# A change to a kernel

A Trainium2 kernel in raw Bass. Each change is traced through the code before it is run; then its result is given, and at the end why.

## The inputs

From the reference program:

~~~python
D_MODEL = 1024
BATCH = 1
SEQ = 2048
DEPTH = 1
DEC_BATCH = 1
DEC_SEQ = 32
PAST_LEN = 256
CHUNK = 64
D_CONV = D_MODEL // 2
D_LRU = D_MODEL - D_CONV
N_LRU_HEADS = 8
LRU_HEAD_DIM = D_LRU // N_LRU_HEADS
CONV_A_WIDTH = 3
CONV_B_WIDTH = 4
LRU_C = 8.0
N_GROUPS = 4
EXPERTS_PER_GROUP = 4
N_EXPERTS = N_GROUPS * EXPERTS_PER_GROUP
TOP_K_INNER = 2
D_EXPERT = D_MODEL // 4
D_IN_PROJ = 3 * D_CONV + 2 * D_LRU
ALPHA = (2.0 * DEPTH) ** 0.25
BETA = (8.0 * DEPTH) ** -0.25
LN_EPS = 1e-5
kernel_name = "hybrid_conv_rglru_hiermoe_stream_step"
_drawn_inputs = setup_inputs
def setup_inputs(seed: int = 0) -> dict:
    key = jax.random.key(seed)
    ks = jax.random.split(key, 24)
    f32 = jnp.float32
    nrm = lambda k, shp, s: jax.random.normal(k, shp, f32) * s
    L = DEPTH
    u = jax.random.uniform(ks[13], (L, D_LRU), f32, 0.9, 0.999)
    a_base = u ** (1.0 / LRU_C)
    return {
        "x_prompt": nrm(ks[0], (BATCH, SEQ, D_MODEL), 1.0),
        "x_sample": nrm(ks[1], (DEC_BATCH, DEC_SEQ, D_MODEL), 1.0),
        "state_conv_a": nrm(ks[2], (L, DEC_BATCH, CONV_A_WIDTH - 1, D_CONV), 1.0),
        "state_conv_b": nrm(ks[3], (L, DEC_BATCH, CONV_B_WIDTH - 1, D_LRU), 1.0),
        "state_lru_h": nrm(ks[4], (L, DEC_BATCH, D_LRU), 0.5),
        "ln1_g": 1.0 + nrm(ks[5], (L, D_MODEL), 0.02),
        "ln1_b": nrm(ks[6], (L, D_MODEL), 0.02),
        "w_in": nrm(ks[7], (L, D_MODEL, D_IN_PROJ), D_MODEL ** -0.5),
        "conv_a_w": nrm(ks[8], (L, CONV_A_WIDTH, D_CONV), CONV_A_WIDTH ** -0.5),
        "conv_b_w": nrm(ks[9], (L, CONV_B_WIDTH, D_LRU), CONV_B_WIDTH ** -0.5),
        "conv_b_bias": nrm(ks[10], (L, D_LRU), 0.02),
        "lru_wa": nrm(ks[11], (L, N_LRU_HEADS, LRU_HEAD_DIM, LRU_HEAD_DIM), LRU_HEAD_DIM ** -0.5),
        "lru_ba": nrm(ks[12], (L, D_LRU), 0.1),
        "lru_wx": nrm(ks[14], (L, N_LRU_HEADS, LRU_HEAD_DIM, LRU_HEAD_DIM), LRU_HEAD_DIM ** -0.5),
        "lru_bx": nrm(ks[15], (L, D_LRU), 0.1),
        "lru_lambda": jnp.log(a_base) - jnp.log1p(-a_base),
        "w_out": nrm(ks[16], (L, D_MODEL, D_MODEL), BETA * D_MODEL ** -0.5),
        "ln2_g": 1.0 + nrm(ks[17], (L, D_MODEL), 0.02),
        "ln2_b": nrm(ks[18], (L, D_MODEL), 0.02),
        "w_router_group": nrm(ks[19], (L, D_MODEL, N_GROUPS), D_MODEL ** -0.5),
        "w_router_expert": nrm(ks[20], (L, D_MODEL, N_EXPERTS), D_MODEL ** -0.5),
        "moe_w1": nrm(ks[21], (L, N_EXPERTS, D_MODEL, D_EXPERT), D_MODEL ** -0.5),
        "moe_w3": nrm(ks[22], (L, N_EXPERTS, D_MODEL, D_EXPERT), D_MODEL ** -0.5),
        "moe_w2": nrm(ks[23], (L, N_EXPERTS, D_EXPERT, D_MODEL), BETA * D_EXPERT ** -0.5),
    }
def setup_inputs(seed=0):
    import zlib
    import numpy as np
    out = dict(_drawn_inputs(seed))
    spreads = {}
    factors = {}
    for name, (base, spread) in spreads.items():
        noise = np.random.default_rng([zlib.crc32(name.encode()), seed]).standard_normal(out[name].shape)
        drawn = base * np.exp(spread * noise) if base else spread * noise
        out[name] = __import__('jax').numpy.asarray(drawn.astype(out[name].dtype))
    for name, factor in factors.items():
        out[name] = (out[name] * factor).astype(out[name].dtype)
    return out
~~~

## The kernel

This version passes the check below. Parts that the changes do not touch are left out, as marked.

~~~python
from contextlib import ExitStack
import concourse.bass as bass
from concourse import mybir
F32 = mybir.dt.float32
F32R = mybir.dt.float32r
I32 = mybir.dt.int32
ALU = mybir.AluOpType
ACT = mybir.ActivationFunctionType
AX = mybir.AxisListType
P = 128
D = 1024
KT = D // P
SEQ, DEC = 2048, 32
TOK = SEQ + DEC
CHUNK = 416
NCH = TOK // CHUNK
# ... lines 17 to 20 left out
GROUPS = 4
MT = 5
WP = MT + 1
XP = KT // 2
NT = -(-TOK // P)
TAIL = TOK - (NT - 1) * P
ROWS = NT * P
NG, NE_G, NE = 4, 4, 16
FE = 256
FT = FE // P
TOPK = 2
STEPS = (TOPK * TOK + NE * P) // P
NR = NG + NE
ALPHA = 2.0 ** 0.25
# ... lines 35 to 37 left out
XS = 4
FEWEST = -(-TOPK * TOK // P)
NRING = 8
# ... lines 41 to 47 stand in the diff
SA_P, SB_P, SA_S, SB_S, SH_P, SH_S, NST = 0, 2, 5, 7, 10, 11, 12
C_ID, C_TRI, C_ONE, C_IO = 0, P, 2 * P, 3 * P
C_DEC = 4 * P
# ... lines 51 to 53 left out
C_PAD = C_SEG + NT * NE
NCONST = C_PAD + 1
class Mixer:
    pass
def mixer(nc, ctx, x_t, w_in, w_lru, w_out, chan, y_scr, states, x_rows, wreg, x_raw, xs_scr, g_scr, o_scr):
    def sb(name, shape, dt=F32):
        return ctx.enter_context(nc.sbuf_tensor(name, shape, dt))
    def sem(name):
        return ctx.enter_context(nc.semaphore(name))
# ... lines 63 to 89 left out
    zero = x_raw[:].rearrange("p a b c -> p (a b c)")[:, 0:D]
# ... lines 91 to 143 left out
    s_zero, s_zo = sem("s_zero"), sem("s_zo")
# ... lines 145 to 185 left out
        early, late = range(XP // 2), range(XP // 2, XP)
# ... lines 187 to 203 left out
        stored = 16 * (GROUPS * (NCH + 1) - 2)
# ... lines 205 to 253 left out
    def mix_scalar(act):
# ... lines 255 to 341 left out
        def fill(q):
            act.wait_ge(s_zero, 1)
# ... lines 344 to 349 stand in the diff
            with act.Fori(0, NCH - 1) as c:
# ... lines 351 to 361 stand in the diff
    def mix_vector(dve):
        def split_w(j, i):
            raw, hi, lo = raw_piece(i)
            dve.wait_ge(s_whi, j * WP + (i + 1))
            dve.tensor_tensor(lo, raw, hi.bitcast(F32), ALU.subtract).then_inc(s_wlo, 1)
# ... lines 367 to 374 left out
        def split_x(c, n):
            dve.wait_ge(s_xhi, c * XP + (n + 1))
            at = bass.ds(c * CHUNK, CHUNK)
            dve.tensor_tensor(x_lo[:, 2 * n:2 * n + 2, at], x_raw[:, n % 2],
                              x_hi[:, 2 * n:2 * n + 2, at].bitcast(F32), ALU.subtract).then_inc(s_xlo, 1)
        def step(j, c, last, split):
# ... lines 381 to 399 left out
            for s, d, m in segs(last):
                ins = dve.tensor_tensor(u[:, 2 + d:2 + d + m], ps_va[:, s:s + m], ya[:, s:s + m], ALU.mult)
# ... lines 402 to 414 left out
            for s, d, m in segs(last):
                ins = dve.tensor_tensor(ya[:, d:d + m], ya[:, d:d + m], ps_b[:, s:s + m], ALU.mult)
# ... lines 417 to 542 left out
    mx = Mixer()
    mx.engines = (mix_sync, mix_gpsimd, mix_tensor, mix_scalar, mix_vector)
    mx.banks = (ps_vb_c, ps_va_b, ps_r_i, ps_g)
    mx.wo_hi, mx.wo_lo, mx.y_hi, mx.y_lo, mx.y_raw, mx.x1_t = wo_hi, wo_lo, y_hi, y_lo, y_raw, x1_t
    mx.ring, mx.squares, mx.wr, mx.ln_g, mx.ln_b = ring, squares, wr, ln_g, ln_b
    mx.s_yraw, mx.s_yhi, mx.s_ylo, mx.s_x = s_yraw, s_yhi, s_ylo, s_x
    mx.s_mm, mx.s_vb, mx.s_c, mx.s_u, mx.s_ya, mx.s_thi = s_mm, s_vb, s_c, s_u, s_ya, s_thi
    mx.s_wlo, mx.s_st_out, mx.s_zo, mx.s_gel = s_wlo, s_st_out, s_zo, s_gel
    return mx
class Router:
    def __init__(self, nc, ctx, logits, hot, place, small, xs_scr, g_scr, ring):
        def sb(name, shape, dt=F32):
            return ctx.enter_context(nc.sbuf_tensor(name, shape, dt))
        def sem(name):
            return ctx.enter_context(nc.semaphore(name))
# ... lines 558 to 561 left out
        self.big = sb("r_big", [P, 2, NG, NE_G])
        self.mx = sb("r_mx", [P, 2])
        self.both = sb("r_both", [P, 2, NE])
        self.rec = sb("r_rec", [P, 2, 2])
        self.slf = sb("r_slf", [P, 2, TOPK])
        self.run = sb("r_run", [P, NE])
        self.start = sb("r_start", [P, NE])
        self.hot, self.place = hot, place
# ... lines 570 to 577 left out
        self.count = 0
    def then(self, dve, ins):
        self.count += 1
        ins.then_inc(self.s_dve, 1)
        dve.wait_ge(self.s_dve, self.count)
    def assign(self, dve, n):
        t0, m = GROUPED[n]
        then = lambda ins: self.then(dve, ins)
# ... lines 586 to 588 left out
        mx, big, dif, m2 = self.mx[:, 0:m], self.big[:, 0:m], self.dif[:, 0:m, 0:NG], self.dif[:, 0:m, NG]
# ... lines 590 to 609 left out
        then(dve.scalar_tensor_tensor(out=e4b, in0=oh0, scalar=-1e30, in1=e4, op0=ALU.mult, op1=ALU.add))
# ... lines 611 to 636 left out
        then = lambda ins: self.then(dve, ins)
# ... lines 638 to 646 left out
        big = self.big[:, 0:m].rearrange("p t g e -> p t (g e)")
# ... lines 648 to 661 left out
        for t, rows, c in todo:
# ... lines 663 to 665 left out
        for t, rows, c in todo:
            pool.indirect_dma_start(self.g_scr, bass.IndirectOffsetOnAxis(self.sli[0:rows, t, c:c + 1], 0),
                                    self.wts[0:rows, t, c:c + 1], None).then_inc(self.s_gs, 16)
    def landed(self, n):
        return 16 * TOPK * sum(GROUPED[i][1] for i in range(n % 4, n + 1, 4))
def mix_project_phase(nc, x_t, w_in, w_lru, chan, y_scr, states, x_rows, w_out, w_router, ln, consts_in,
                      xs_scr, g_scr, o_scr, logits, small, wreg, x_raw, rt):
    with ExitStack() as ctx:
        mx = mixer(nc, ctx, x_t, w_in, w_lru, w_out, chan, y_scr, states, x_rows, wreg, x_raw, xs_scr, g_scr, o_scr)
# ... lines 675 to 677 left out
        def sb(name, shape, dt=F32):
            return ctx.enter_context(nc.sbuf_tensor(name, shape, dt))
        def sem(name):
            return ctx.enter_context(nc.semaphore(name))
        squares, wr, ring = mx.squares, mx.wr, mx.ring
        ident, before, ones = (squares[:, i] for i in range(3))
        wo_hi, wo_lo, y_hi, y_lo, y_raw, x1_t = mx.wo_hi, mx.wo_lo, mx.y_hi, mx.y_lo, mx.y_raw, mx.x1_t
        ln_g, ln_b = mx.ln_g, mx.ln_b
        stats = sb("stats", [P, 2, 2, 6])
        mv = sb("mv", [P, 2, 2])
        std = sb("std", [P, 2])
        rstd = sb("rstd", [P, 2])
# ... lines 690 to 701 left out
        s_bn, s_mv = sem("s_bn"), sem("s_mv")
        s_std, s_rstd = sem("s_std"), sem("s_rstd")
# ... lines 704 to 710 left out
        def _(pool):
            mix_gpsimd(pool)
            pool.wait_ge(mx.s_mm[MT - 1], STEPS_MIX - 1)
            pool.dma_start(squares, consts_in[:, C_ID:C_ID + 3 * P].rearrange("p (a n) -> p a n", n=P)).then_inc(s_c, 16)
            pool.dma_start(wr, w_router).then_inc(s_c, 16)
            pool.dma_start(small[:], consts_in[:, C_DEC:C_SEG]).then_inc(s_sm, 16)
            pool.dma_start(rt.start[:], consts_in[:, C_IO:C_IO + NE]).then_inc(s_sm, 16)
# ... lines 718 to 724 stand in the diff
        @block.sync
        def _(sp):
            mix_sync(sp)
            for t in range(2, NT):
# ... lines 729 to 734 left out
                if t < 4:
                    sp.wait_ge(mx.s_mm[NRING // 2 - 1], STEPS_MIX)
                if t >= NRING:
                    old = [n for n, (t0, m) in enumerate(GROUPED) if t0 <= t - NRING < t0 + m][0]
                    sp.wait_ge(rt.s_sc[old % 4], rt.landed(old))
                sp.dma_start(ring[t % NRING], x_rows[t * P:t * P + P, :]).then_inc(s_x[t % 4], 16)
            sp.wait_ge(mx.s_st_out, 16)
        @block.tensor
        def _(pe):
# ... lines 744 to 778 left out
            early, late = list(range(KT - 2)), list(range(KT - 2, KT))
# ... lines 780 to 796 left out
        def _(act):
            mix_scalar(act)
            for t in range(NT):
# ... lines 800 to 804 left out
                act.wait_ge(s_mv, t + 1)
                act.activation(std[:, par:par + 1], mv[:, par, 1:2], ACT.Sqrt, bias=eps[:]).then_inc(s_std, 1)
# ... lines 807 to 813 left out
        def _(dve):
# ... lines 815 to 818 left out
            mix_vector(dve)
            dve.wait_ge(s_sm, 32)
# ... lines 821 to 827 stand in the diff
                dve.wait_ge(s_x[t % 4], 16 * (t // 4) + 16)
                for f in range(2):
                    c = slice(f * 512, f * 512 + 512)
                    ins = dve.scalar_tensor_tensor(out=v[:, c], in0=v[:, c], scalar=ALPHA, in1=ps_m[par][:, c],
                                                   op0=ALU.mult, op1=ALU.add)
                ins.then_inc(s_s, 1)
                dve.wait_ge(s_s, t + 1)
                for f in range(2):
                    ins = dve.bn_stats(stats[:, par, f], v[:, f * 512:f * 512 + 512])
                ins.then_inc(s_bn, 1)
                dve.wait_ge(s_bn, t + 1)
                dve.bn_aggr(mv[:, par], stats[:, par]).then_inc(s_mv, 1)
# ... lines 840 to 845 left out
                dve.wait_ge(s_mv, t + 1)
# ... lines 847 to 862 left out
class ExpertWeights:
    def __init__(self, nc, ctx):
        def sb(name, shape, dt=F32):
            return ctx.enter_context(nc.sbuf_tensor(name, shape, dt))
        def sem(name):
            return ctx.enter_context(nc.semaphore(name))
        self.w13_raw = sb("w13_raw", [P, KT, 2 * FE])
# ... lines 870 to 875 left out
        self.s_13hi, self.s_13lo = sem("s_13hi"), sem("s_13lo")
# ... lines 877 to 885 left out
    def lo13(self, eng, n, at, halves=(0, 1)):
        for i in halves:
            eng.wait_ge(self.s_13hi, n * 2 + (i + 1))
            eng.tensor_tensor(self.half(self.w13_lo, at, i), self.raw_half(i),
                              self.half(self.w13_hi, at, i).bitcast(F32), ALU.subtract).then_inc(self.s_13lo, 1)
    def hi2(self, act, n, at):
        act.wait_ge(self.s_r2, n * 16 + 16)
        act.activation(self.w2_hi[:, at].rearrange("p o k n -> p (o k) n"), self.w2_raw[:], ACT.Copy).then_inc(self.s_2hi, 1)
    def lo2(self, eng, n, at):
        eng.wait_ge(self.s_2hi, n + 1)
# ... lines 896 to 898 left out
def moe_phase(nc, rt, xs_scr, g_scr, o_scr, fin_scr, y_out, w13, w2, ln, consts_in, wreg, x_raw):
    with ExitStack() as ctx:
        def sb(name, shape, dt=F32):
            return ctx.enter_context(nc.sbuf_tensor(name, shape, dt))
        def sem(name):
            return ctx.enter_context(nc.semaphore(name))
        ew = ExpertWeights(nc, ctx)
        w13_hi, w13_lo, w2_hi, w2_lo = ew.w13_hi, ew.w13_lo, ew.w2_hi, ew.w2_lo
        s_13lo, s_2lo = ew.s_13lo, ew.s_2lo
# ... lines 908 to 914 stand in the diff
        xt_lo = sb("xt_lo", [P, 2, KT, P], F32R)
        sil = sb("sil", [P, FE])
# ... lines 917 to 920 left out
        cnt, up, ntile, ecum, base, back, step_of, off, fix, thr = (ecol[:, i] for i in range(10))
        nti = sb("nti", [P, 2, NE], I32)
        past = sb("past", [P, NE - 1])
        sel = sb("sel", [P, 2, NE - 1])
# ... lines 925 to 940 stand in the diff
        fin = sb("fin", [P, NT, 3], I32)
        id_f = sb("id_f", [P, 2, 3], I32)
        stats = sb("stats2", [P, 2, 6])
        mv = sb("mv2", [P, 2, 2])
        std, rstd = sb("std2", [P, 2]), sb("rstd2", [P, 2])
# ... lines 946 to 949 left out
        ps_o = [ctx.enter_context(nc.psum_tensor(f"ps_o{i}", [P, 512], F32)) for i in range(2)]
        ps_c = ctx.enter_context(nc.psum_tensor("ps_cnt2", [P, 512], F32))
        s_con, s_vals, s_pp, s_plan = sem("s_con"), sem("s_vals"), sem("s_pp"), sem("s_plan")
# ... lines 953 to 957 left out
        s_o, s_ev, s_xr = sem("s_o"), sem("s_ev"), sem("s_xr")
        s_st = [sem(f"s_st{i}") for i in range(2)]
# ... lines 960 to 999 stand in the diff
            return isinstance(s, int) and s < n
        def slot(par, h):
            return bass.ds((h % 2) * 2 + par, 1)
# ... lines 1003 to 1005 left out
        def _(sp):
            def load(s, par):
# ... lines 1008 to 1012 left out
                sp.dma_start(xg[:, par], xs_scr[bass.ds(row, P), :]).then_inc(s_xg[par], 16)
                return row
            def load_gate(s, par, h, row):
                there, free = count(sp, h * 16), count(sp, s - (XS - 1))
                if not early(s, 2):
                    sp.wait_ge(s_g[par], there)
                if not early(s, XS):
                    sp.wait_ge(s_ev, free)
                sp.dma_start(gate[:, slot(par, h)], g_scr[bass.ds(row, P), :]).then_inc(s_g[par], 16)
            def store(s, par):
                sp.wait_ge(s_ev, s + 1)
                sp.dma_start(o_scr[bass.ds(s * P, P), :], out[:, par]).then_inc(s_st[par], 16)
# ... lines 1025 to 1028 left out
            def step(s, par, h, left, tiles):
                if left == 2:
                    row = load(s + 3, 1 - par)
                if not early(s, 1):
# ... lines 1033 to 1039 stand in the diff
                sp.wait_ge(rt.s_sc[n % 4], rt.landed(n))
            ahead = [load(s, s) for s in range(2)]
            sp.wait_ge(rt.s_gs, 16 * TOPK * NT)
# ... lines 1043 to 1045 left out
            last, _ = steps(sp, step, order)
            store(last, 1)
            more, every = count(sp, last * 8 + 24), count(sp, last * 8 + 8)
            sp.wait_ge(s_g[0], 16)
            sp.wait_ge(s_xg[0], more)
            sp.wait_ge(s_g[0], more)
# ... lines 1052 to 1054 left out
        def _(pool):
            def load(e, half=None):
                raw, src, done = (ew.w2_raw[:], w2, ew.s_r2) if half is None else (ew.raw_half(half), w13, ew.s_r13[half])
                at = slice(0, None) if half is None else slice(half * (KT // 2), (half + 1) * (KT // 2))
                src = src[e][:, at] if isinstance(e, int) else src[bass.ds(e, 1), :, at].rearrange("o p k n -> p (o k) n")
                pool.dma_start(raw, src).then_inc(done, 16)
            def weights(e):
                first, second, third = (count(pool, v) for v in (e * 2 - 1, e * 2, e))
                pool.wait_ge(s_13lo, 1)
                pool.wait_ge(s_13lo, first)
                load(e, 0)
                pool.wait_ge(s_13lo, 1)
                pool.wait_ge(s_13lo, second)
# ... lines 1068 to 1073 left out
            load(0)
            for n in (LAST - 1, LAST):
                rt.scatter(pool, n)
# ... lines 1077 to 1103 stand in the diff
                pool.wait_ge(s_fn, done)
# ... lines 1105 to 1137 stand in the diff
            def turn(s, par, h):
                pe.wait_ge(s_xg[par], h * 16 + 16)
                pe.wait_ge(s_xlo, s)
# ... lines 1141 to 1143 left out
            def output(s, expert):
                at = expert % 2
# ... lines 1146 to 1150 left out
                for k in range(FT):
                    for n, (x, w) in enumerate(((ht_hi, w2_hi), (ht_hi, w2_lo), (ht_lo, w2_hi))):
                        for f in range(2):
                            mm = pe.matmul(ps_o[f][:], x[:, k],
                                           w[:, bass.ds(at, 1), k, f * 512:f * 512 + 512].rearrange("p o n -> p (o n)"),
# ... lines 1156 to 1162 stand in the diff
                at = expert % 2
                if left:
                    turn(s + 1, 1 - par, h if par == 0 else h + 1)
                pe.wait_ge(s_xlo, s + 1)
                pe.wait_ge(s_13lo, expert * 2 + 2)
# ... lines 1168 to 1180 left out
            pe.wait_ge(s_con, 16)
            rt.counts(pe, LAST, ps_c, consts[:, C_TRI:C_TRI + P], consts[:, C_ONE:C_ONE + P])
            pe.wait_ge(s_vals, 1)
            pe.wait_ge(rt.s_read, LAST + 1)
            for i in range(4):
                mm = pe.matmul(ps_c[0:1, 128 + i * (PLAN + 1):128 + (i + 1) * (PLAN + 1)], vals[:, i:i + 1],
# ... lines 1187 to 1193 stand in the diff
                pe.matmul(ps_h[1][:, 0:P], consts[:, C_ID:C_ID + P], consts[:, C_ID:C_ID + P], start=True, stop=True)
            turn(0, 0, 0)
            last, _ = steps(pe, step)
            output(last, pe.value_load(plan[0:1, 0, bass.ds(last, 1)], min_val=0, max_val=NE - 1))
        @block.scalar
        def _(act):
# ... lines 1200 to 1206 left out
                act.activation(xt_hi[:, par], ps_x[:], ACT.Copy).then_inc(s_xhi, 1)
            def residual(s, par, h):
                act.wait_ge(s_xg[par], h * 16 + 16)
# ... lines 1210 to 1216 stand in the diff
                expert = act.value_load(plan[0:1, 0, bass.ds(s, 1)], min_val=0, max_val=NE - 1)
                split = act.value_load(plan[0:1, 2, bass.ds(s, 1)], min_val=0, max_val=1)
                at = bass.ds((expert + 1) % 2, 1)
                if not early(s, 1):
# ... lines 1221 to 1224 left out
                with act.If(split):
                    ew.hi13(act, expert + 1, at)
                act.wait_ge(s_h, s + 1)
# ... lines 1228 to 1234 stand in the diff
                    if not early(s, 1):
                        act.wait_ge(s_o, s)
                    ew.hi2(act, expert + 1, at)
# ... lines 1238 to 1240 left out
            ew.hi13(act, 0, first)
            ew.hi2(act, 0, first)
            x_hi(0, 0)
            residual(0, 0, 0)
# ... lines 1245 to 1251 stand in the diff
                rt.then(dve, ins)
            def h_lo(s):
# ... lines 1254 to 1258 left out
            def evict(s, par, h):
# ... lines 1260 to 1263 left out
                for f in range(2):
                    c = slice(f * 512, f * 512 + 512)
                    ins = dve.tensor_tensor(out[:, par, c], ps_o[f][:], flat(xr[:, slot(par, h), c]), ALU.add)
                ins.then_inc(s_ev, 1)
            def step(s, par, h, left, tiles):
                expert = dve.value_load(plan[0:1, 0, bass.ds(s, 1)], min_val=0, max_val=NE - 1)
                split = dve.value_load(plan[0:1, 2, bass.ds(s, 1)], min_val=0, max_val=1)
                at = bass.ds((expert + 1) % 2, 1)
                if not early(s, 1):
                    h_lo(s - 1)
                if left:
                    x_lo(s + 1, 1 - par)
# ... lines 1276 to 1284 stand in the diff
                dve.wait_ge(s_th, s)
                dve.wait_ge(s_g[par], h * 16 + 16)
                dve.scalar_tensor_tensor(out=hid[:], in0=sil[:], scalar=gate[:, slot(par, h)],
                                         in1=ps_h[par][:, FE:2 * FE], op0=ALU.mult, op1=ALU.mult).then_inc(s_hid, 1)
                with dve.If(split):
                    ew.lo13(dve, expert + 1, at, (1,))
                if not early(s, 1):
                    evict(s - 1, 1 - par, h - (1 - par))
# ... lines 1293 to 1328 stand in the diff
                then(dve.tensor_tensor(cnt, rt.run[:], rt.start[:], ALU.subtract))
                dve.tensor_scalar(back, cnt, float(-P), 0.0, ALU.add, ALU.max)
                then(dve.tensor_scalar(nti[:, 0], cnt, float(P - 1), None, ALU.add))
# ... lines 1332 to 1356 left out
                dve.tensor_copy(plan[:], ps_c[0:1, 128:128 + 4 * (PLAN + 1)].rearrange("p (a s) -> p a s", a=4)).then_inc(s_plan, 1)
            def slots():
                then(dve.tensor_tensor(base, ecum, ntile, ALU.subtract))
                then(dve.tensor_scalar(base, base, float(P), None, ALU.mult))
                then(dve.tensor_tensor(off, base, rt.start[:], ALU.subtract))
                then(dve.tensor_scalar(up, ntile, -1.0, float(P), ALU.add, ALU.mult))
# ... lines 1363 to 1380 stand in the diff
                dve.tensor_reduce(need[:], fcol[:, 2], AX.X, ALU.max).then_inc(s_need, 1)
                dve.wait_ge(s_need, 1)
# ... lines 1383 to 1393 stand in the diff
                then(dve.tensor_copy(tot2, ps_o[0][:, 0:NT * NE].rearrange("p (t e) -> p e t", e=NE)))
                then(dve.tensor_tensor_scan(line(inc2), consts[:, C_SEG:C_SEG + NT * NE], line(tot2), 0.0, ALU.mult, ALU.add))
# ... lines 1396 to 1407 stand in the diff
                then(dve.tensor_scalar(fcol[:, 1], fcol[:, 0], float(TAIL), float(P - TAIL), ALU.is_ge, ALU.mult))
                dve.scalar_tensor_tensor(out=fcol[:, 3], in0=tok1, scalar=float(-1 - (NT - 1) * P), in1=fcol[:, 2],
                                         op0=ALU.add, op1=ALU.mult)
                then(dve.tensor_tensor(fcol[:, 0], fcol[:, 0], fcol[:, 1], ALU.add))
# ... lines 1412 to 1418 left out
            dve.wait_ge(s_con, 16)
            plan_steps()
            later_experts()
# ... lines 1422 to 1442 stand in the diff
    g_scr = nc.dram_tensor("g_scr", (NE * CAP, 1), F32, kind="Internal").ap()
    o_scr = nc.dram_tensor("o_scr", (PLAN * P, D), F32, kind="Internal").ap()
    fin_scr = nc.dram_tensor("fin_scr", (ROWS, 3), I32, kind="Internal").ap()
    with ExitStack() as ctx:
        x_raw = ctx.enter_context(nc.sbuf_tensor("x_raw", [P, 2, 2, CHUNK], F32))
# ... lines 1448 to 1450 left out
        hot = late[:, 0:TOPK * NT * NE].rearrange("p (c t e) -> p c t e", c=TOPK, e=NE)
        place = late[:, TOPK * NT * NE:(TOPK + 1) * NT * NE].rearrange("p (t e) -> p t e", e=NE)
        small = ctx.enter_context(nc.sbuf_tensor("small", [P, NSMALL], F32))
        shape = [P, MT, KT, P]
        with ExitStack() as own:
            w_hi, w_lo = (own.enter_context(nc.sbuf_tensor(n, shape, F32R)) for n in ("w_hi", "w_lo"))
        w_hi_p, w_lo_p = (ctx.enter_context(nc.sbuf_tensor(n, shape, F32)) for n in ("w_hi_p", "w_lo_p"))
        wreg = w_hi, w_lo, w_hi_p, w_lo_p
        ring = [t[:, i].rearrange("p k n -> p (k n)") for t in (w_hi_p, w_lo_p) for i in range(NRING // 2)]
        rt = Router(nc, ctx, logits, hot, place, small, xs_scr, g_scr, ring)
# ... lines 1461 to 1508 left out
    rows = s.transpose(2, 1, 0).reshape(NST, GROUPS * P)
# ... lines 1510 to 1526 left out
~~~

## The check

Each version is built for the chip and then run in the instruction-level simulator with its race detector on. The run must end, and the outputs must be finite and agree with the reference within bounds. A version can fail by a data race, a semaphore race, a deadlock, NaN or inf, wrong values, a read of memory that it has not written, or a refusal by the build. The simulator fills memory that was never written with NaN and refuses most reads of bytes that still belong to an earlier tile. The race detector takes semaphore waits and drains, with what follows from them, as order. Queue order serves between TensorE's matmuls and transposes, except in the row-tile case below; on another engine it does not order a compute instruction's write after an earlier compute instruction's read, whatever the distance. It also counts as data races, when nothing orders them, two engines on one PSUM bank and 32-partition quadrant, reads included; two matmuls from different row tiles of one tiling mode into one bank and quadrant; and two Pool instructions in which different Q7 cores both read or both write the same 16 partitions, the cores being counted from each operand's start partition. A wait on an engine's compute instruction covers its earlier compute instructions. Most reads of SBUF or PSUM bytes last written under another tensor's name are refused, padding included.

## Change 1, to the kernel above

~~~diff
--- before.py
+++ after.py
@@ -41,7 +41,7 @@
 FLAST = 2
 FPAIR = NT - 3 - 2 * FLAST
 FTAIL = FPAIR + FLAST + 1
-OFILL, STORED = 5, 8
+STORED, OFILL = 8, 8
 PLAN = 2 * ((STEPS - NT) // 2 + 1 + FTAIL)
 GROUPED = [(t, 2) for t in range(0, NT - 3, 2)] + [(NT - 3, 1), (NT - 2, 2)]
 (CA0, CA1, CA2, CB0, CB1, CB2, CB3, CBIAS, RBIAS, IBIAS, LAM, HA0, HA1, HB0, HB1, HB2, HPREV, NCOL) = range(18)
@@ -344,6 +344,8 @@
             for i in range(2):
                 act.dma_start(xs_scr[bass.ds((q * 2 + i) * CAP, P), :], zero).then_inc(s_zo, 16)
                 act.dma_start(g_scr[bass.ds((q * 2 + i) * CAP, P), :], zero[:, 0:1]).then_inc(s_zo, 16)
+                act.dma_start(o_scr[bass.ds((q * 2 + i + (STEPS - NE)) * P, P), :], zero).then_inc(s_zo, 16)
+        def fill_results(q):
             for i in range(OFILL):
                 act.dma_start(o_scr[bass.ds((q * OFILL + i + STORED) * P, P), :], zero).then_inc(s_zo, 16)
         with act.Fori(1, GROUPS - 1) as j:
@@ -351,11 +353,12 @@
                 fill((j - 1) * (NCH - 1) + c)
                 step(j, c, False, None)
             step(j, NCH - 1, True, lambda i: split_w(j + 1, i))
-        assert (GROUPS - 2) * (NCH - 1) * 2 == NE and NE // 2 * OFILL + STORED == STEPS and STORED <= (-(-FEWEST // 2) - FTAIL) * 2
+        assert (GROUPS - 2) * (NCH - 1) * 2 == NE and (NCH - 2) * OFILL + STORED == STEPS - NE and STORED <= (-(-FEWEST // 2) - FTAIL) * 2
         def last_splits(i):
             for k in ((4, 5), (6,), (7,), (8, 9), (), ())[i]:
                 split_w_out(k)
         with act.Fori(0, NCH - 2) as c:
+            fill_results(c)
             step(GROUPS - 1, c, False, None)
         step(GROUPS - 1, NCH - 2, False, lambda i: split_w_out(i) if i < XP else None)
         step(GROUPS - 1, NCH - 1, True, last_splits)
@@ -718,7 +721,7 @@
             pool.wait_ge(mx.s_mm[MT - 1], STEPS_MIX)
             pool.dma_start(ln_g, ln[:, 0]).then_inc(s_ln, 16)
             pool.dma_start(ln_b, ln[:, 1]).then_inc(s_ln, 16)
-            pool.wait_ge(mx.s_zo, (2 * NE + NE // 2 * OFILL) * 16)
+            pool.wait_ge(mx.s_zo, (3 * NE + (NCH - 2) * OFILL) * 16)
             for n in range(LAST - 1):
                 rt.scatter(pool, n)
             pool.wait_ge(s_ln, 32)
@@ -821,7 +824,7 @@
             rt.then(dve, dve.tensor_scalar(rt.start[:], rt.start[:], float(CAP), None, ALU.mult))
             rt.then(dve, dve.tensor_copy(rt.run[:], rt.start[:]))
             dve.wait_ge(s_ln, 32)
-            dve.wait_ge(mx.s_zo, (2 * NE + NE // 2 * OFILL) * 16)
+            dve.wait_ge(mx.s_zo, (3 * NE + (NCH - 2) * OFILL) * 16)
             for t in range(NT):
                 par, v = t % 2, ring[t % NRING]
                 dve.wait_ge(s_m, t + 1)
@@ -908,7 +911,7 @@
         rows = lambda t, a, b: t[:, a:b].rearrange("p a k n -> p a (k n)")
         xr, xg, out = rows(wreg[2], 0, XS), rows(wreg[3], 0, 2), rows(wreg[3], 2, 4)
         gate = sb("gate", [P, XS])
-        consts = sb("consts_sb", [P, NCONST])
+        consts = sb("consts_sb", [P, P + D])
         plan = sb("plan", [1, 4, PLAN + 1], I32)
         planned = sb("planned", [1, 2], I32)
         xt_hi = sb("xt_hi", [P, 2, KT, P], F32R)
@@ -925,16 +928,16 @@
         scol = sb("scol", [P, 8])
         vals = sb("vals", [P, 4])
         pairs = sb("pairs", [1, 2])
-        big = sb("big", [P, NT, NE])
         slf = sb("slf", [P, TOPK, NT])
         ln2 = sb("ln2_sb", [P, 2, D])
-        v = [rows(wreg[i], 4, 5)[:, 0] for i in (2, 3)]
-        v1 = x_raw[:].rearrange("p a b c -> p (a b c)")[:, 0:D]
+        raw = [ew.w13_raw[:].rearrange("p k n -> p (k n)")[:, i * D:(i + 1) * D] for i in range(4)]
+        v = [rows(wreg[i], 4, 5)[:, 0] for i in (2, 3)] + [consts[:, P:P + D]] + raw[0:2]
+        v1 = [x_raw[:].rearrange("p a b c -> p (a b c)")[:, 0:D], sb("v1", [P, D])[:]] + raw[2:4]
+        part = lambda i, n, e: v[i][:, n * NT * NE:(n + 1) * NT * NE].rearrange("p (a b) -> p a b", b=e)
+        tot2, inc2, later, big = part(0, 0, NT), part(0, 1, NT), part(1, 0, NE), part(1, 1, NE)
+        fcol = v[0][:, 2 * NT * NE:2 * NT * NE + 4 * NT].rearrange("p (a b) -> p a b", a=4)
+        fin_e = v[1][:, 2 * NT * NE:2 * NT * NE + 2 * NE].rearrange("p (a b) -> p a b", a=2)
         last_e = sb("last_e", [P, NT])
-        later, rank = sb("later", [P, NT, NE]), big
-        tot2, inc2 = (v[0][:, i * NT * NE:(i + 1) * NT * NE].rearrange("p (e t) -> p e t", e=NE) for i in range(2))
-        fin_e = sb("fin_e", [P, 2, NE])
-        fcol = sb("fcol", [P, 4, NT])
         fint = sb("fint", [P, 4, NT], I32)
         need = sb("need", [P, 1])
         rec = sb("fin_rec", [P, NT, 3], I32)
@@ -960,40 +963,46 @@
         s_later, s_cnt2, s_tot2, s_need, s_row, s_pairs = (
             sem(n) for n in ("s_later", "s_cnt2", "s_tot2", "s_need", "s_row", "s_pairs"))
         s_rec, s_put, s_fin, s_idf, s_ln2, s_eps = (sem(n) for n in ("s_rec", "s_put", "s_finin", "s_idf", "s_ln2", "s_eps"))
-        s_v, s_sum, s_bn, s_mv, s_std, s_rstd, s_fx, s_fn, s_y = (
-            sem(n) for n in ("s_v", "s_fsum", "s_bn2", "s_mv2", "s_std2", "s_rstd2", "s_fx", "s_fn", "s_yout"))
+        s_v = [sem(f"s_v{i}") for i in range(5)]
+        s_sum, s_bn, s_mv, s_std, s_rstd, s_fx, s_fn, s_y = (
+            sem(n) for n in ("s_fsum", "s_bn2", "s_mv2", "s_std2", "s_rstd2", "s_fx", "s_fn", "s_yout"))
         block = ctx.enter_context(nc.Block())
         first = bass.ds(0, 1)
         LAST = len(GROUPED) - 1
         def steps(eng, emit, ready=None):
             eng.wait_ge(s_plan, 1)
-            for s in range(4):
+            for s in range(6):
                 emit(s, s % 2, s // 2, 2, None)
             eng.wait_ge(s_pairs, 1)
-            pairs = eng.value_load(planned[0:1, 0:1], min_val=0, max_val=PLAN // 2 - FTAIL - 2) + (FTAIL + 2)
-            with eng.Fori(2, PLAN // 2 - FTAIL) as h:
+            pairs = eng.value_load(planned[0:1, 0:1], min_val=0, max_val=PLAN // 2 - FTAIL - 3) + (FTAIL + 3)
+            with eng.Fori(3, PLAN // 2 - FTAIL) as h:
                 with eng.If(h < pairs - FTAIL):
                     emit(h * 2, 0, h, 2, None)
                     emit(h * 2 + 1, 1, h, 2, None)
             if ready:
                 ready()
-            def pair(f, b, h):
-                emit(h * 2, 0, h, 2, (None, (f, b), None))
-                emit(h * 2 + 1, 1, h, 2, ((f + 1, 1 - b), None, (f, b)))
+            def pair(tile, h, more):
+                emit(h * 2, 0, h, 2, (None, None, tile(-1)) if more else None)
+                emit(h * 2 + 1, 1, h, 2, (tile(1), tile(0), None))
             h = pairs - FTAIL
             emit(h * 2, 0, h, 2, None)
-            emit(h * 2 + 1, 1, h, 2, ((0, 0), None, None))
+            emit(h * 2 + 1, 1, h, 2, (last_tile(0), None, None))
             for f in range(2):
-                pair(f, f, pairs - (FTAIL - 1 - f))
+                pair(lambda n: last_tile(f + n), pairs - (FTAIL - 1 - f), f)
             with eng.Fori(0, (FPAIR - 2) // 2) as i:
-                for n in range(2):
-                    pair(i * 2 + (2 + n), n, i * 2 + (pairs - (FTAIL - 3 - n)))
-            tile = lambda f: (f, f % 2)
+                for at in range(2):
+                    pair(lambda n: (i * 2 + (2 + at + n), (at + n) % 2, (at + n) % 2, i + (2 + at + n) // 2),
+                         i * 2 + (pairs - (FTAIL - 3 - at)), True)
             for n in range(2 * FLAST):
                 f = FPAIR + n
                 emit(pairs * 2 - (2 * FLAST - n), n % 2, pairs - (FLAST - n // 2), min(2, 2 * FLAST - 1 - n),
-                     (tile(f + 1), tile(f), tile(f - 1) if n else None))
+                     (last_tile(f + 1), last_tile(f), last_tile(f - 1)))
             return pairs * 2 - 1, pairs - 1
+        def last_tile(f):
+            at = f - FPAIR
+            b = f % 2 if at <= 0 else (2, 1, 0, 2, 3, 4)[at - 1]
+            used = {2: at // 4, 3: 0, 4: 0}.get(b, f // 2 if at <= 0 else FPAIR // 2 + 1 - b)
+            return f, b, f % 2 if f < NT - 2 else f - NT + 4, used
         def count(eng, value):
             return value if isinstance(value, int) else eng.compute_val(value)
         def early(s, n):
@@ -1033,7 +1042,7 @@
                     store(s - 1, 1 - par)
                 if left == 2:
                     load_gate(s + 3, 1 - par, h + 1 + par, row)
-            sp.dma_start(consts[:], consts_in).then_inc(s_con, 16)
+            sp.dma_start(consts[:, 0:NCONST], consts_in).then_inc(s_con, 16)
             sp.dma_start(ln2[:], ln[:, 2:4]).then_inc(s_ln2, 16)
             sp.wait_ge(s_plan, 1)
             for n in range(LAST - 3, LAST + 1):
@@ -1077,27 +1086,35 @@
             for par in range(2):
                 pool.wait_ge(s_xg[par], 16)
             weights(1)
-            def fetch(f, b, stored):
-                summed, free, copied = (count(pool, n) for n in (f, f * 16 - 16, f + 1))
+            def fetch(tile, stored):
+                f, b, c, used = tile
+                fixed = isinstance(f, int)
                 if early(f, 1):
                     pool.wait_ge(s_fin, 16)
-                else:
+                if b >= 3:
+                    pool.wait_ge(s_13lo, 2 * NE)
+                elif not early(f, 2):
+                    taken, landed = count(pool, f - 1), count(pool, f * 16 - (16 if b < 2 and not (fixed and f > FPAIR) else 32))
                     pool.wait_ge(s_sum, 1)
-                    pool.wait_ge(s_sum, summed)
-                if not early(f, 2):
-                    pool.wait_ge(s_y, 16)
-                    pool.wait_ge(s_y, free)
-                pool.tensor_copy(id_f[:, b], fin[:, bass.ds(f, 1)].rearrange("p o n -> p (o n)")).then_inc(s_idf, 1)
+                    pool.wait_ge(s_sum, taken)
+                    if not (b == 2 and used == 0):
+                        pool.wait_ge(s_y, 16)
+                        pool.wait_ge(s_y, landed)
+                if not fixed:
+                    copied = count(pool, f - 1)
+                    pool.tensor_copy(id_f[:, b], fin[:, bass.ds(f, 1)].rearrange("p o n -> p (o n)")).then_inc(s_idf, 1)
                 for par in range(2):
                     done = count(pool, stored[par] * 16)
                     pool.wait_ge(s_st[par], 16)
                     pool.wait_ge(s_st[par], done)
-                pool.wait_ge(s_idf, 1)
-                pool.wait_ge(s_idf, copied)
-                for c, to in enumerate((v[b], v1)):
-                    pool.indirect_dma_start(to, None, o_scr[0:STEPS * P],
-                                            bass.IndirectOffsetOnAxis(id_f[:, b, 1 + c:2 + c], 0)).then_inc(s_v, 16)
-            def put(f, b):
+                if not fixed:
+                    pool.wait_ge(s_idf, 1)
+                    pool.wait_ge(s_idf, copied)
+                for i, to in enumerate((v[b], v1[c])):
+                    at = fin[:, f, 1 + i:2 + i] if fixed else id_f[:, b, 1 + i:2 + i]
+                    pool.indirect_dma_start(to, None, o_scr[0:STEPS * P], bass.IndirectOffsetOnAxis(at, 0)).then_inc(s_v[b], 16)
+            def put(tile):
+                f, b, _, _ = tile
                 n = TAIL if early(f, 1) else P
                 done, before = count(pool, f + 1), count(pool, f * 16)
                 pool.wait_ge(s_fn, 1)
@@ -1105,33 +1122,30 @@
                 if not early(f, 1):
                     pool.wait_ge(s_y, 16)
                     pool.wait_ge(s_y, before)
-                pool.indirect_dma_start(y_out, bass.IndirectOffsetOnAxis(id_f[0:n, b, 0:1], 0),
-                                        v[b][0:n], None).then_inc(s_y, 16)
+                at = fin[0:n, f, 0:1] if isinstance(f, int) else id_f[0:n, b, 0:1]
+                pool.indirect_dma_start(y_out, bass.IndirectOffsetOnAxis(at, 0), v[b][0:n], None).then_inc(s_y, 16)
             def step(s, par, h, left, tiles):
                 if tiles:
                     get, add, norm = tiles
                     stored = (h, h - 1) if par == 0 else (h, h)
-                    if get and not (add and norm):
-                        fetch(*get, stored)
+                    if get:
+                        fetch(get, stored)
                     if norm:
-                        put(*norm)
-                    if get and add and norm:
-                        fetch(*get, stored)
+                        put(norm)
                 more = pool.value_load(plan[0:1, 3, bass.ds(s, 1)], min_val=0, max_val=1)
                 with pool.If(more):
                     weights(pool.value_load(plan[0:1, 0, bass.ds(s, 1)], min_val=0, max_val=NE - 3) + 2)
-                if early(s, 1):
+                if isinstance(s, int) and s == 2:
                     pool.wait_ge(s_rec, 1)
                     for t in range(NT):
                         pool.indirect_dma_start(fin_scr, bass.IndirectOffsetOnAxis(fint[:, 3, t:t + 1], 0),
                                                 rec[:, t], None).then_inc(s_put, 16)
             _, pair = steps(pool, step)
-            put(NT - 4, (NT - 4) % 2)
-            fetch(NT - 2, (NT - 2) % 2, (pair + 1, pair))
-            put(NT - 3, (NT - 3) % 2)
-            fetch(NT - 1, (NT - 1) % 2, (pair + 1, pair + 1))
-            put(NT - 2, (NT - 2) % 2)
-            put(NT - 1, (NT - 1) % 2)
+            fetch(last_tile(NT - 2), (pair + 1, pair))
+            put(last_tile(NT - 4))
+            fetch(last_tile(NT - 1), (pair + 1, pair + 1))
+            for f in range(NT - 3, NT):
+                put(last_tile(f))
             pool.wait_ge(s_y, 16 * NT)
         @block.tensor
         def _(pe):
@@ -1156,7 +1170,7 @@
                                            start=(k == 0 and n == 0), stop=(k == FT - 1 and n == 2))
                 mm.then_inc(s_o, 1)
             def step(s, par, h, left, tiles):
-                if isinstance(s, int) and s == 1:
+                if isinstance(s, int) and s == 3:
                     pe.wait_ge(s_need, 1)
                     pe.matmul(ps_c[0:1, 384:512], need[:], consts[:, C_ID:C_ID + P], start=True, stop=True).then_inc(s_row, 1)
                 expert = pe.value_load(plan[0:1, 0, bass.ds(s, 1)], min_val=0, max_val=NE - 1)
@@ -1187,7 +1201,7 @@
                                consts[:, C_ID:C_ID + PLAN + 1], start=True, stop=True)
             mm.then_inc(s_pp, 1)
             pe.wait_ge(s_later, 1)
-            of = later[:].rearrange("p t e -> p (t e)")
+            of = later.rearrange("p t e -> p (t e)")
             pe.matmul(ps_o[1][:, 0:NT * NE], consts[:, C_TRI:C_TRI + P], of, start=True, stop=True)
             pe.matmul(ps_o[0][:, 0:NT * NE], consts[:, C_ONE:C_ONE + P], of, start=True, stop=True).then_inc(s_cnt2, 1)
             for i in range(40):
@@ -1210,7 +1224,8 @@
                 if not early(s, XS):
                     act.wait_ge(s_ev, s - (XS - 1))
                 act.activation(flat(xr[:, slot(par, h)]), xg[:, par], ACT.Copy, scale=ALPHA / 2).then_inc(s_xr, 1)
-            def root(f, b):
+            def root(tile):
+                f, b = tile[0], tile[2] % 2
                 act.wait_ge(s_mv, f + 1)
                 act.activation(std[:, b:b + 1], mv[:, b, 1:2], ACT.Sqrt, bias=eps[:]).then_inc(s_std, 1)
             def step(s, par, h, left, tiles):
@@ -1228,7 +1243,7 @@
                 act.wait_ge(s_hid, s)
                 act.activation(sil[:], ps_h[par][:, 0:FE], ACT.Silu).then_inc(s_sil, 1)
                 if tiles and tiles[1]:
-                    root(*tiles[1])
+                    root(tiles[1])
                     if left:
                         act.activation(idle[:], eps[:], ACT.Silu)
                 with act.If(split):
@@ -1245,7 +1260,7 @@
             last, _ = steps(act, step)
             h_hi(last)
             for f in range(NT - 3, NT):
-                root(f, f % 2)
+                root(last_tile(f))
         @block.vector
         def _(dve):
             def then(ins):
@@ -1276,9 +1291,9 @@
                 if tiles:
                     _, add, norm = tiles
                     if norm:
-                        fin_norm(*norm)
+                        fin_norm(norm)
                     if add:
-                        fin_sum(*add)
+                        fin_sum(add)
                 with dve.If(split):
                     ew.lo13(dve, expert + 1, at, (0,))
                 dve.wait_ge(s_sil, s + 1)
@@ -1293,36 +1308,40 @@
                 with dve.If(split):
                     ew.lo2(dve, expert + 1, at)
                 if isinstance(s, int) and s == 1:
+                    records()
+                if isinstance(s, int) and s == 3:
                     count_pairs()
                 dve.wait_ge(s_hid, 1)
                 dve.wait_ge(s_hid, s + 1)
-            def fin_sum(f, b):
-                n = TAIL if early(f, 1) else P
-                dve.wait_ge(s_v, f * 32 + 32)
-                dve.tensor_tensor(v[b][0:n], v[b][0:n], v1[0:n], ALU.add).then_inc(s_sum, 1)
+            def fin_sum(tile):
+                f, b, c, used = tile
+                n, m = TAIL if early(f, 1) else P, c % 2
+                dve.wait_ge(s_v[b], used * 32 + 32)
+                dve.tensor_tensor(v[b][0:n], v[b][0:n], v1[c][0:n], ALU.add).then_inc(s_sum, 1)
                 dve.wait_ge(s_sum, f + 1)
-                for c in range(2):
-                    ins = dve.bn_stats(stats[0:n, c], v[b][0:n, c * 512:c * 512 + 512])
+                for i in range(2):
+                    ins = dve.bn_stats(stats[0:n, i], v[b][0:n, i * 512:i * 512 + 512])
                 ins.then_inc(s_bn, 1)
                 done = count(dve, f + 1)
                 dve.wait_ge(s_bn, 1)
                 dve.wait_ge(s_bn, done)
-                dve.bn_aggr(mv[0:n, b], stats[0:n]).then_inc(s_mv, 1)
-            def fin_norm(f, b):
-                n = TAIL if early(f, 1) else P
+                dve.bn_aggr(mv[0:n, m], stats[0:n]).then_inc(s_mv, 1)
+            def fin_norm(tile):
+                f, b, c, _ = tile
+                n, m = TAIL if early(f, 1) else P, c % 2
                 dve.wait_ge(s_std, f + 1)
-                dve.reciprocal(rstd[0:n, b:b + 1], std[0:n, b:b + 1]).then_inc(s_rstd, 1)
-                dve.scalar_tensor_tensor(out=v[b][0:n], in0=v[b][0:n], scalar=mv[0:n, b, 0:1], in1=ln2[0:n, 0],
+                dve.reciprocal(rstd[0:n, m:m + 1], std[0:n, m:m + 1]).then_inc(s_rstd, 1)
+                dve.scalar_tensor_tensor(out=v[b][0:n], in0=v[b][0:n], scalar=mv[0:n, m, 0:1], in1=ln2[0:n, 0],
                                          op0=ALU.subtract, op1=ALU.mult).then_inc(s_fx, 1)
                 dve.wait_ge(s_rstd, f + 1)
                 dve.wait_ge(s_fx, f + 1)
-                dve.scalar_tensor_tensor(out=v[b][0:n], in0=v[b][0:n], scalar=rstd[0:n, b:b + 1], in1=ln2[0:n, 1],
+                dve.scalar_tensor_tensor(out=v[b][0:n], in0=v[b][0:n], scalar=rstd[0:n, m:m + 1], in1=ln2[0:n, 1],
                                          op0=ALU.mult, op1=ALU.add).then_inc(s_fn, 1)
             def count_pairs():
                 dve.wait_ge(s_row, 1)
                 dve.tensor_copy(pairs[:, 1:2], planned[:, 1:2])
                 then(dve.tensor_reduce(pairs[:, 0:1], ps_c[0:1, 384:512], AX.X, ALU.max))
-                dve.scalar_tensor_tensor(out=planned[:, 0:1], in0=pairs[:, 1:2], scalar=float(NE // 2 - FTAIL - 2), in1=pairs[:, 0:1],
+                dve.scalar_tensor_tensor(out=planned[:, 0:1], in0=pairs[:, 1:2], scalar=float(NE // 2 - FTAIL - 3), in1=pairs[:, 0:1],
                                          op0=ALU.add, op1=ALU.max).then_inc(s_pairs, 1)
             def plan_steps():
                 tok1 = rt.small[:, C_TOK - C_DEC:C_TOK - C_DEC + 1]
@@ -1363,18 +1382,19 @@
                 dve.tensor_tensor(thr, up, rt.start[:], ALU.add)
                 then(dve.tensor_tensor(fix, up, back, ALU.subtract))
                 bt = lambda ap: ap.unsqueeze(1).broadcast_to((P, NT, NE))
-                then(dve.tensor_tensor(big[:], rt.place[:], bt(thr), ALU.is_ge))
-                then(dve.tensor_tensor(big[:], big[:], bt(fix), ALU.mult))
-                then(dve.tensor_tensor(big[:], big[:], rt.place[:], ALU.add))
-                then(dve.tensor_tensor(rt.place[:], big[:], bt(off), ALU.add))
+                then(dve.tensor_tensor(big, rt.place[:], bt(thr), ALU.is_ge))
+                then(dve.tensor_tensor(big, big, bt(fix), ALU.mult))
+                then(dve.tensor_tensor(big, big, rt.place[:], ALU.add))
+                then(dve.tensor_tensor(rt.place[:], big, bt(off), ALU.add))
+            def records():
                 for c in range(TOPK):
-                    then(dve.tensor_tensor(big[:], rt.hot[:, c], rt.place[:], ALU.mult))
-                    then(dve.tensor_reduce(slf[:, c], big[:], AX.X, ALU.add))
+                    then(dve.tensor_tensor(big, rt.hot[:, c], rt.place[:], ALU.mult))
+                    then(dve.tensor_reduce(slf[:, c], big, AX.X, ALU.add))
                 dve.tensor_copy(rec[:, :, 1:3].rearrange("p t c -> p c t"), slf[:])
                 then(dve.tensor_tensor(fcol[:, 0], slf[:, 0], slf[:, 1], ALU.max))
                 then(dve.tensor_scalar(fint[:, 0], fcol[:, 0], float(2 * P), None, ALU.add))
                 then(dve.tensor_scalar(fint[:, 0], fint[:, 0], 8, None, ALU.logical_shift_right))
-                then(dve.scalar_tensor_tensor(out=fcol[:, 1], in0=fint[:, 0], scalar=2.0, in1=fint[:, 2],
+                then(dve.scalar_tensor_tensor(out=fcol[:, 1], in0=fint[:, 0], scalar=3.0, in1=fint[:, 2],
                                               op0=ALU.subtract, op1=ALU.subtract))
                 then(dve.scalar_tensor_tensor(out=fcol[:, 2], in0=fint[:, 2], scalar=float(FPAIR), in1=fcol[:, 1],
                                               op0=ALU.is_lt, op1=ALU.mult))
@@ -1383,11 +1403,11 @@
                 dve.nop().then_inc(s_rec, 1)
             def later_experts():
                 over = consts[:, C_IO + 1:C_IO + 1 + NE].unsqueeze(1).broadcast_to((P, NT, NE))
-                then(dve.tensor_tensor(big[:], rt.hot[:, 0], rt.hot[:, 1], ALU.add))
-                then(dve.tensor_tensor(later[:], big[:], over, ALU.mult))
-                then(dve.tensor_reduce(last_e[:], later[:], AX.X, ALU.max))
+                then(dve.tensor_tensor(big, rt.hot[:, 0], rt.hot[:, 1], ALU.add))
+                then(dve.tensor_tensor(later, big, over, ALU.mult))
+                then(dve.tensor_reduce(last_e[:], later, AX.X, ALU.max))
                 then(dve.tensor_tensor(last_e[:], last_e[:], rt.small[:, C_INV - C_DEC:C_INV - C_DEC + NT], ALU.add))
-                dve.tensor_tensor(later[:], later[:], last_e[:].unsqueeze(2).broadcast_to((P, NT, NE)), ALU.is_equal).then_inc(s_later, 1)
+                dve.tensor_tensor(later, later, last_e[:].unsqueeze(2).broadcast_to((P, NT, NE)), ALU.is_equal).then_inc(s_later, 1)
             def ranks():
                 dve.wait_ge(s_cnt2, 1)
                 line = lambda t: t.rearrange("p a b -> p (a b)")
@@ -1396,12 +1416,12 @@
                 dve.tensor_tensor(tot2, inc2, tot2, ALU.subtract)
                 then(dve.tensor_tensor_scan(fin_e[:, 0], consts[:, C_ONE:C_ONE + NE], inc2[:, :, NT - 1], 0.0, ALU.mult, ALU.add))
                 then(dve.tensor_tensor(fin_e[:, 1], fin_e[:, 0], inc2[:, :, NT - 1], ALU.subtract))
-                dve.tensor_tensor(rank[:], tot2.rearrange("p e t -> p t e"),
+                dve.tensor_tensor(big, tot2.rearrange("p e t -> p t e"),
                                   ps_o[1][:, 0:NT * NE].rearrange("p (t e) -> p t e", e=NE), ALU.add).then_inc(s_tot2, 1)
                 dve.wait_ge(s_tot2, 1)
-                then(dve.tensor_tensor(rank[:], rank[:], fin_e[:, 1].unsqueeze(1).broadcast_to((P, NT, NE)), ALU.add))
-                then(dve.tensor_tensor(rank[:], rank[:], later[:], ALU.mult))
-                then(dve.tensor_reduce(fcol[:, 0], rank[:], AX.X, ALU.add))
+                then(dve.tensor_tensor(big, big, fin_e[:, 1].unsqueeze(1).broadcast_to((P, NT, NE)), ALU.add))
+                then(dve.tensor_tensor(big, big, later, ALU.mult))
+                then(dve.tensor_reduce(fcol[:, 0], big, AX.X, ALU.add))
                 tok1, inv = (rt.small[:, c - C_DEC:c - C_DEC + NT] for c in (C_TOK, C_INV))
                 dve.tensor_scalar(fcol[:, 2], inv, 2.0 ** -17, None, ALU.mult)
                 dve.tensor_scalar(rec[:, :, 0], tok1, -1.0, None, ALU.add)
@@ -1422,21 +1442,21 @@
             ew.lo13(dve, 0, first)
             ew.lo2(dve, 0, first)
             ranks()
+            slots()
             x_lo(0, 0)
-            slots()
             dve.memset(mv[:], 0.0)
             dve.memset(eps[:], LN_EPS).then_inc(s_eps, 1)
             dve.wait_ge(s_eps, 1)
             dve.wait_ge(s_ln2, 16)
             last, pair = steps(dve, step)
             h_lo(last)
-            fin_norm(NT - 4, (NT - 4) % 2)
-            fin_sum(NT - 3, (NT - 3) % 2)
+            fin_norm(last_tile(NT - 4))
             evict(last, 1, pair)
+            fin_sum(last_tile(NT - 3))
             for f in (NT - 3, NT - 2):
-                fin_norm(f, f % 2)
-                fin_sum(f + 1, (f + 1) % 2)
-            fin_norm(NT - 1, (NT - 1) % 2)
+                fin_norm(last_tile(f))
+                fin_sum(last_tile(f + 1))
+            fin_norm(last_tile(NT - 1))
 def program(nc, x_t, x_rows, w_in, w_lru, chan, w_out, w_router, ln, w13, w2, consts_in, y_out, states):
     y_scr = nc.dram_tensor("y_scr", (KT, P, ROWS), F32, kind="Internal").ap()
     xs_scr = nc.dram_tensor("xs_scr", (NE * CAP, D), F32, kind="Internal").ap()
~~~

### Trace

1. Inventory, in the diff's order.
   - OFILL becomes 8, STORED stays 8.
   - `fill` gains one o_scr store per i; new `fill_results(c)` runs in the last group. Both raise s_zo.
   - The assert and the two s_zo waits change.
   - moe buffers: consts widens to P+D. `big`, `later`, `fcol`, `fin_e` move into v[0] and v[1]. v gets five entries and v1 four, over consts, a new v1 and w13_raw.
   - s_v becomes five semaphores.
   - `steps` peels six steps, the tail reschedules the norm, and `last_tile` is new.
   - Pool `fetch`/`put` get new waits, fixed indices taken from `fin`, and `copied = f - 1`. fin_scr stores move to step 2.
   - PE: the `need` matmul moves to step 3. ACT: `root` takes a tile.
   - DVE: `records()` runs after step 1 and `count_pairs()` after step 3. The constants 2→3 change, and the final order changes.

2. Constants. NCH=5, NT=17, TAIL=32, STEPS=(4160+2048)//128=48, FEWEST=33, FPAIR=17-3-4=10, FTAIL=13, PLAN=2*(15+1+13)=58. The assert gives 2*4*2=16, 3*8+8=32=48-16, and 8 <= (17-13)*2=8. All three parts hold.

3. Zero fill. `fill(q)`, q 0..7, writes o_scr tiles 32..47. `fill_results(c)`, c 0..2, writes c*8+i+8, so 8..31. Tiles 0..7 are left to stored steps. The increments are 8*2*3+3*8=72, and the waits ask (48+24)*16. Does x_raw still hold zeros in the last group? The lines that might reload it are left out. The printed code shows no conflict.

4. Pair count. `pairs` is planned+16 with planned at most 13, hence at most 29=PLAN//2. `count_pairs` subtracts FTAIL+3 where it subtracted FTAIL+2, and `fcol[:, 1]` subtracts 3 where it subtracted 2, so the resulting total is the same. Tile f is still fetched when steps through pair pairs-13+f are stored. The first fetch is at h=pairs-13>=3, after the six peeled steps.

5. Does moving `records` lock anything? DVE ends step 1 with `s_need` and `s_rec`. Pool waits s_rec at step 2 and PE waits s_need at step 3. DVE waits s_row at the end of step 3, which PE raises at the start of its step 3. s_pairs is awaited only after step 5. The chain runs forward.

6. Relocated scratch. tot2 and inc2 fill v[0] columns 0..543 and fcol 544..611. later and big fill v[1] columns 0..543 and fin_e 544..575. All are finished before s_rec, and Pool passes s_rec before any fetch into v[0] or v[1]. Views stay under the names w_hi_p and w_lo_p. C_ID lies in consts columns 0..127, outside v[2], so the step-3 matmul keeps its operand.

7. Per-buffer counts. `last_tile` gives: f=10 b0 used 5; f=11 b2 used 0; f=12 b1 used 5; f=13 b0 used 6; f=14 b2 used 1; f=15 b3 used 0; f=16 b4 used 0. In the loop, i=0 at=0 n=1 gives f=3, b1, used 1. At i=3 at=1 n=1 it gives f=10, b0, used 3+2=5. Each equals the number of earlier fetches into that buffer, so `s_v[b] >= used*32+32` asks for the right amount.

8. s_y and s_sum in `fetch`. f=2 asks s_sum>=1 and s_y>=16: tile 0 was summed in pair 0 and put at the even step of pair 1. f=12 asks s_sum>=11 and s_y>=160, so the put of tile 9 has landed. f=13 asks 176 and f=14 asks 192, covering tiles 10 and 11. f=15 and 16 wait on `s_13lo` 32, when the last raw weights have been read, provided every expert is split. These producers precede their waits.

9. mv and std slots. For f=14 c=0 and for f=15 c=2, so both use m=0. Can `bn_aggr` of 15 overwrite mv[:,0] while the norm of 14 reads it? `dve.wait_ge(s_sum, f + 1)` in `fin_sum(15)` waits on an instruction after that norm, covering the read. ACT writes std[0] after s_mv>=16, later still.

10. s_idf in `fetch`. The only printed increment is
    `pool.tensor_copy(id_f[:, b], fin[...]).then_inc(s_idf, 1)`
    under `if not fixed:`, and the wait is `pool.wait_ge(s_idf, copied)` with `copied = count(pool, f - 1)`. Which fetches are fixed?
    - `emit(h * 2 + 1, 1, h, 2, (last_tile(0), None, None))`: f=0, an int.
    - pair f=0 gets `last_tile(1)` and pair f=1 gets `last_tile(2)`: f=1 and f=2, ints.
    
    So tiles 0, 1 and 2 raise nothing. The Fori begins at i=0, at=0, and its get is tile(1): `i * 2 + (2 + at + n)` = 0+2+0+1 = 3. That value is an expression on the loop register, so `fixed` is False.

11. Run that first trip. Pool passes the s_sum and s_y waits for f=3 (s_sum>=2, s_y>=32), copies id_f[:,1] and s_idf becomes 1. The stored waits pass. `wait_ge(s_idf, 1)` passes. `wait_ge(s_idf, copied)` asks 3-1=2. The next increment is in the fetch of tile 4, behind this wait on the same Pool queue.

12. Might another increment supply the missing one? Before the change the wait was f+1, and the fetch of tile f was itself the (f+1)-th increment, so `fetch` alone accounted for the whole count. With three fetches made fixed, tile f brings s_idf to f-2, one less than f-1. No printed line adds one.

13. Consequences. The loads of tile 3 are never issued, so DVE stops in `fin_sum` of tile 3 at `s_v[1] >= 64`, where only 32 has arrived. ACT and PE then stop behind DVE. The loop always makes (10-2)//2=4 trips, so every input and schedule reaches this.

14. Remaining places. The SBUF change is roughly +4096 for v1, minus about 2.5 KiB for big, later, fcol and fin_e, plus the wider consts; the total cannot be formed here. The final order, `evict(last)` before `fin_sum(14)`, frees the last store before the fetch of tile 16, with no cycle.

15. Weighing. The fill, pair count, buffer reuse and s_v counts hold on the printed lines. The s_idf wait at tile 3 is one too high and certain on every schedule. No race was found on the printed lines ahead of it. The forecast is a hang, with Pool waiting for s_idf to reach 2 while it stands at 1.

Verdict before the run: it deadlocks (chance of passing: 4 in 100).

### Result

The version read memory that it had not written, or went out of bounds.

~~~text
RuntimeError: Attempt to read data for sbuf tensor id_f (id: 91) accessed memory that's uninitialized
~~~

## Trying a fix

The message says that `id_f` was read before it was written; it names no tile. `last_tile(0)`, `last_tile(1)` and `last_tile(2)` are ints, so `fetch` takes their indices from `fin` and skips the copy. The first loop trip then calls `put(tile(-1))` with `i * 2 + 1`, an expression for tile 1, and `put` reads `id_f[0:n, 1, 0:1]`. That happens at the even step, before the odd step fetches tile 3, so before the hang of trace steps 10 and 11. Next, tile 2 would read `id_f[:, 0]`. The line `fixed = isinstance(f, int)` set this off. Tiles 1 and 2 need copies when fetched; mending `put` would leave the count short. Copies then start at tile 1, so tile f brings `s_idf` to f, not f - 1.

~~~diff
--- before.py
+++ after.py
@@ -1089,5 +1089,5 @@
             def fetch(tile, stored):
                 f, b, c, used = tile
-                fixed = isinstance(f, int)
+                fixed = isinstance(f, int) and f not in (1, 2)
                 if early(f, 1):
                     pool.wait_ge(s_fin, 16)
@@ -1102,5 +1102,5 @@
                         pool.wait_ge(s_y, landed)
                 if not fixed:
-                    copied = count(pool, f - 1)
+                    copied = count(pool, f)
                     pool.tensor_copy(id_f[:, b], fin[:, bass.ds(f, 1)].rearrange("p o n -> p (o n)")).then_inc(s_idf, 1)
                 for par in range(2):
~~~

Tiles 1 and 2 now fill both halves of `id_f` before the loop's puts read them. Tile 3 raises `s_idf` to 3 and waits for 3; its copy follows the put of tile 1, since `s_y` has reached 32. Tiles 11 to 16 stay on `fin`, as do their puts. No space is added. A second fault hidden behind this read, in the tail or the relocated buffers, is the main risk; the printed counts there agree, so a pass is likelier. Chance of passing: 77 in 100.

The patched version passed the check.

The pass confirms that, in the check, the two edits together clear the read and no hang follows; the patched version was not run on a chip. Neither edit was run alone. The patch cures the fault: tiles 1 and 2 are copied before their puts. It gives up the direct use of `fin` in those two fetches, adding two copies with their waits. Letting `put` read `fin` for tiles 1 and 2 instead would need a run-time branch, or a peeled trip whose fetches of tiles 3 and 4 still copy, since the loop's tile number is no Python int, and also a wait for `f - 2` in `fetch` (not run).

## Why change 1 failed

The rule that bytes must be written before they are read is the checker's. Before the change every `fetch` copied its tile's record into `id_f` and every `put` read it there, so the two could not disagree about the source. By the code a chip would be harmed too: the 128 row indices for `y_out` would be leftover bytes (not run).

The trace in hindsight. Step 11 went wrong. It said Pool "passes the s_sum and s_y waits for f=3 (s_sum>=2, s_y>=32)". The 32 on s_y includes the put of tile 1, and that put was never walked. Step 10 asked which fetches are fixed but did not ask the same of `at = fin[0:n, f, 0:1] if isinstance(f, int) else id_f[0:n, b, 0:1]`. It was assumed that a tile keeps one kind of index from fetch to put.

The s_idf count itself was right: tile 3 waits for 2 where 1 has arrived, so the failing version would also hang there if it got past the read (not run). The patched version does not have this fault, since its tiles 1 to 10 all increment and each waits for `f`. But the read of `id_f` comes first, so step 13 was wrong that "every input and schedule reaches this", and step 15, which put the hang first, was wrong in its order.

Step 4 was also loose, without bearing on the result: `fetch` waits for `stored[par] * 16`, and h stores of one parity are pairs 0 to h-1. The fetch of tile 0 at h = pairs-13 therefore waits only for stores through pair pairs-14.

To carry over. When a change picks an index buffer by whether a tile number is a Python int, follow each tile that crosses between unrolled code and a loop, in either direction, through both its fetch and its put, and check that the buffer each one reads already holds that tile's indices. The two need not be the same buffer: tiles 9 and 10 are fetched through `id_f` and put through `fin`, which was loaded before.
